# A change to a kernel

A Trainium2 kernel in Tile for eight cores. Each change is traced through the code before it is run; then its result is given, and at the end why.

## The inputs

From the reference program:

~~~python
D_MODEL = 1024
BATCH = 1
SEQ = 1024
DEPTH = 1
A_GROUPS = 4
A_GROUP_CH = 128
A_CHUNK = 128
A_WIDTH = A_GROUPS * A_GROUP_CH
B_HEADS = 4
B_HEAD_DIM = 128
B_CONV = 4
B_CHUNK = 64
B_WIDTH = B_HEADS * B_HEAD_DIM
C_PATTERNS = ((128, 1), (512, 4), (2048, 16))
C_GROUPS = 3
C_HEADS = 4
C_HEAD_DIM = 128
C_BLOCK = 128
C_WIDTH = C_HEADS * C_HEAD_DIM
C_QK_W = C_GROUPS * C_WIDTH
REL_BUCKETS = 32
REL_MAX_DIST = 2048
N_BRANCH = 3
BRANCH_W = 512
N_IN = 2 * A_WIDTH + 4 * B_WIDTH + 2 * B_HEADS + 2 * C_QK_W + C_WIDTH + N_BRANCH * D_MODEL
MOE_GROUPS = 4
MOE_EXPERTS_PER_GROUP = 8
MOE_EXPERTS = MOE_GROUPS * MOE_EXPERTS_PER_GROUP
MOE_TOPK = 2
MOE_FF = 512
MOE_BLOCK = 128
EPS = 1e-6
kernel_name = 'hybrid_gated_parallel_mixers_hier_moe'
~~~

The reference program's inputs, by name, type and shape, before any split over the cores:

~~~text
x: bfloat16 [1, 1024, 1024]
norm_mix_g: bfloat16 [1, 1024]
w_in: bfloat16 [1, 1024, 9736]
a_ln_g: bfloat16 [1, 512]
a_ln_b: bfloat16 [1, 512]
a_w_s: bfloat16 [1, 4, 128, 128]
a_b_s: bfloat16 [1, 4, 128]
b_conv_w: bfloat16 [1, 4, 1536]
b_a_log: bfloat16 [1, 4]
b_dt_bias: bfloat16 [1, 4]
b_norm_g: bfloat16 [1, 128]
rel_bias: bfloat16 [32, 12]
w_branch: bfloat16 [1, 3, 512, 1024]
w_out: bfloat16 [1, 1024, 1024]
norm_ffn_g: bfloat16 [1, 1024]
w_group: bfloat16 [1, 1024, 4]
w_expert: bfloat16 [1, 1024, 32]
w1: bfloat16 [1, 32, 1024, 512]
w3: bfloat16 [1, 32, 1024, 512]
w2: bfloat16 [1, 32, 512, 1024]
final_norm_g: bfloat16 [1024]
~~~

## The kernel

This version passes the check below. Parts that the changes do not touch are left out, as marked.

~~~python
import math
import ml_dtypes
import numpy as np
import concourse.bass as bass
from concourse import mybir
from concourse.libnrt import PhysicalAddress
from concourse.replica_groups import get_dma_mask_from_physical, logical_to_physical_core_id
F = mybir.dt.float32
BF = mybir.dt.bfloat16
H = mybir.dt.float16
FR = mybir.dt.float32r
A = mybir.ActivationFunctionType
OP = mybir.AluOpType
AX = mybir.AxisListType
RG = [list(range(8))]
NEG = -30000.0
BIG = 1.0e30
def input_shard_spec():
    r8 = ("core_a", "core_b", "hbm")
    return {
        "w1": (None, r8, None, None),
        "w3": (None, r8, None, None),
        "w2": (None, r8, None, None),
    }
def _route_to_rank0(arm):
    rank = arm.logical % 8
    dst = logical_to_physical_core_id(arm.logical - rank, arm.node_id_4)
    pa = PhysicalAddress.from_phys(dst, node_id=arm.node_id_4)
    mask = get_dma_mask_from_physical(arm.pa.phys, dst)
    while bin(mask).count("1") > 8:
        mask &= mask - 1
    assert bin(mask).count("1") == 8 and pa.rid == arm.pa.rid
    return rank, {"pid": pa.pnc, "routing_id": pa.rid, "dma_engine_mask": mask}
def _bucket(dist):
    n = np.maximum(dist, 0)
    large = 16 + (np.log(np.maximum(n, 1) / 16) / math.log(2048 / 16) * 16).astype(np.int32)
    large = np.minimum(large, 31)
    return np.where(n < 16, n, large).astype(np.int32)
# ... lines 39 to 60 left out
def _consts():
    i = np.arange(128)
    same = (i[:, None] // 64) == (i[None, :] // 64)
    ident = np.eye(128)
# ... lines 65 to 70 left out
    rows = [
# ... lines 72 to 74 left out
        np.tile(i[None, :] + 1, (128, 1)),
# ... lines 76 to 84 left out
NCON = 11
RB0 = 60 * 1024
RC0 = RB0 + 76 * 1024
NBYTES = {F: 4, BF: 2, H: 2, FR: 4, mybir.dt.int32: 4}
class Region:
    def __init__(self, pool, base):
        self.pool, self.top, self.tags = pool, base, {}
    def reserve(self, key, size, bufs=1):
        self.tags[key] = [self.top, size, bufs, 0]
        self.top += size * bufs
    def tile(self, shape, dt, name=None, tag=None, bufs=1, size=None):
        n = NBYTES[dt]
        for d in shape[1:]:
            n *= d
        key = tag or name
        if key not in self.tags:
            slot = (max(n, size or 0) + 63) // 64 * 64
            self.tags[key] = [self.top, slot, bufs, 0]
            self.top += slot * bufs
        ent = self.tags[key]
        base, slot, bufs, cnt = ent
        assert n <= slot, (name, n, slot)
        ent[3] += 1
        return self.pool.tile(shape, dt, name=name, tag="%s_%d" % (key, cnt), offset=base + cnt % bufs * slot)
# ... lines 109 to 111 left out
def kernel(tc, ins, outs):
    nc = tc.nc
    V, S, G, T, Y = nc.vector, nc.scalar, nc.gpsimd, nc.tensor, nc.sync
# ... lines 115 to 141 left out
    scr = nc.dram_tensor("bias_scr", [4, 128, 640], BF)
    def mm(o, l, r, start=True, stop=True, chk=False):
        return T.matmul(o, l, r, start=start, stop=stop, skip_group_check=chk)
    def rsqrt_col(dst, src, eps):
        G.tensor_scalar(dst, src, eps, None, OP.add)
        n = dst.shape[0]
        G.tensor_tensor(dst, dst, neghalf[:n, 0:1].to_broadcast(list(dst.shape)), OP.pow)
    from contextlib import ExitStack
    with ExitStack() as es:
        p0 = es.enter_context(tc.sbuf_pool(name="p0", bufs=1))
        ps = [es.enter_context(tc.psum_pool(name="ps", bufs=1))]
        def pj(shape=(128, 512), dt=F, name="pj"):
            return ps[0].tile(list(shape), dt, tag="pj", bufs=3, name=name)
        def sm(shape=(128, 512), dt=F, name="sm"):
            return ps[0].tile(list(shape), dt, tag="sm", bufs=3, name=name)
        def ga(shape=(128, 512), dt=F, name="ga"):
            return ps[0].tile(list(shape), dt, tag="ga", bufs=2, name=name)
        pm_ = es.enter_context(tc.sbuf_pool(name="pm", bufs=1))
        pA = Region(pm_, 0)
        hc = pA.tile([128, 8, 1024], H, tag="hc", name="hc")
# ... lines 162 to 168 left out
        xB = [p1.tile([128, 1024], BF, name="xB%d" % n, tag="s%d" % n) for n in range(4)]
        for n in range(4):
            Y.dma_start(out=xB[n][:], in_=x[bass.ds(pp * 512 + n * 128, 128), :])
        identb = p0.tile([128, 128], BF, name="identb")
        S.dma_start(out=identb[:], in_=idb_d[:])
        xh = p1.tile([16, 1024], BF, tag="sa2", name="xh")
        S.dma_start(out=xh[:], in_=x[bass.ds(spid % 2 * 496, 16), :])
        con = p0.tile([128, NC0, 128], F, name="con")
        Y.dma_start(out=con[:, 0, :], in_=con_d[:][:, 0, :])
        gm = p0.tile([128, 8], BF, name="gm")
        Y.dma_start(out=gm[:], in_=ins["norm_mix_g"][0].rearrange("(k p) -> p k", p=128))
        per = p0.tile([128, 4], F, name="per")
        Y.dma_start(out=per[:], in_=per_d[:][bass.ds(pid, 1)].rearrange("o a b -> (o a) b"))
        cnm = p1.tile([128, NCON - NC0, 128], F, name="cnm")
        wB = p1.tile([128, 4, 8, 128], BF, tag="wB", name="wB")
        wBv = w_in[:, 1024:3072].rearrange("(k p) (j h c) -> p j k h c", p=128, j=4, h=4)
        wba8 = p1.tile([128, 8, 8], BF, name="wba8")
        def load_wB(j):
            Y.dma_start(
                out=wB[:, j], in_=wBv[:, j, :, bass.ds(hh, 1), :].rearrange("p k o c -> p k (o c)")
            )
        load_wB(1)
        load_wB(0)
        Y.dma_start(out=wba8[:], in_=w_in[:, 3072:3080].rearrange("(k p) c -> p k c", p=128))
        cwb = p1.tile([128, 3, 4], BF, name="cwb")
        cwv = ins["b_conv_w"][0].rearrange("q (j h c) -> c j h q", j=3, h=4)
        def load_cw(j):
            Y.dma_start(out=cwb[:, j, :], in_=cwv[:, j, bass.ds(hh, 1), :].rearrange("c o q -> c (o q)"))
# ... lines 197 to 200 left out
        Y.dma_start(out=cnm[:], in_=con_d[:][:, NC0:NCON, :])
        sc8 = p0.tile([128, 2, 4], BF, name="sc8")
        Y.dma_start(out=sc8[:, 0, :], in_=ins["b_a_log"][0:1, :].to_broadcast([128, 4]))
        Y.dma_start(out=sc8[:, 1, :], in_=ins["b_dt_bias"][0:1, :].to_broadcast([128, 4]))
        load_wB(3)
        Y.dma_start(out=con[:, 1:NC0, :], in_=con_d[:][:, 1:NC0, :])
        ngb = p0.tile([128, 1], BF, name="ngb")
        Y.dma_start(out=ngb[:], in_=ins["b_norm_g"][0].rearrange("(p o) -> p o", o=1))
        wCb = pA.tile([128, 4, 8, 128], BF, tag="wst", bufs=4, name="wCb")
        wCa = pA.tile([128, 4, 8, 128], BF, tag="wst", bufs=4, name="wCa")
        wvu = [pA.tile([128, 8, 512], BF, tag="wst", bufs=4, name="wvu%d" % q) for q in range(2)]
# ... lines 212 to 214 left out
        def ld_C(j):
            src = wCv[:, :, bass.ds(hh, 1), :] if j == 6 else wCq[:, j, :, bass.ds(hh, 1), :]
            return Y.dma_start(out=wC[j], in_=src.rearrange("p k o c -> p k (o c)"))
        for j in (6, 3, 4):
            lastw = ld_C(j)
        def load_wC():
            grd0 = p0.tile([1, 16], H, name="grd0")
            with tc.issue_after(lastw.ins):
                g_ = Y.dma_start(out=grd0[:], in_=ohn[0:1, 0, 0:16])
            with tc.issue_after(g_.ins):
                for j in (5, 0, 1, 2):
                    l_ = ld_C(j)
            for q, c0 in enumerate((512, 0)):
                with tc.issue_after(l_.ins):
                    l_ = Y.dma_start(out=wvu[q][:], in_=w_in[:, c0:c0 + 512].rearrange("(k p) c -> p k c", p=128))
        yd = [nc.dram_tensor("yd%d" % q, [1152, 512], BF) for q in range(2)]
        hd = nc.dram_tensor("h2_all", [1024, 1024], BF)
        rbb = pc.tile([32, 12], BF, name="rbb")
        Y.dma_start(out=rbb[:], in_=ins["rel_bias"][:, :])
        btab = pc.tile([33, 4, 640], BF, tag="lg", bufs=2, name="btab", size=5632)
        Y.dma_start(out=btab[:].rearrange("p a c -> p (a c)"), in_=bt_d[:][bass.ds(pp, 1)].rearrange("o a b -> (o a) b"))
        neghalf = p0.tile([128, 1], F, name="neghalf")
        V.memset(neghalf[:], -0.5)
        epst = p0.tile([128, 1], F, name="epst")
        V.memset(epst[:], 4e-6)
        ident = con[:, C_ID, :]
        gmf = p0.tile([128, 8], F, name="gmf")
        V.tensor_copy(gmf[:], gm[:])
        onesf = p0.tile([128, 128], F, name="onesf")
        G.memset(onesf[:], 1.0)
        onesr = p0.tile([128, 128], FR, name="onesr")
# ... lines 246 to 248 left out
        hi = p1.tile([128, 8, 528], BF, tag="hi", name="hi")
        lo = p1.tile([128, 8, 528], BF, tag="lo", name="lo")
        ss5 = p0.tile([128, 5], F, name="ss5")
        V.memset(ss5[:], 1.0)
        jnk = [p1.tile([128, 1024], BF, name="jnk%d" % q, tag="sq", bufs=2) for q in range(2)]
        pxt = [t(shape=(128, 2, 512), dt=BF, name="pxt") for t in (pj, pj, pj, sm)]
        def stat(n):
            if n % 2:
                V.tensor_tensor_reduce(
                    out=jnk[1][:], in0=xB[n][:], in1=xB[n][:], scale=1.0 / 1024, scalar=0.0,
                    op0=OP.mult, op1=OP.add, accum_out=ss5[:, n:n + 1],
                )
            else:
                S.activation(jnk[0][:], xB[n][:], A.Square, scale=1.0 / 32, accum_out=ss5[:, n:n + 1])
# ... lines 263 to 280 left out
        rs5 = p0.tile([128, 5], F, name="rs5")
        G.tensor_tensor(rs5[:], ss5[:], neghalf[:, 0:1].to_broadcast([128, 5]), OP.pow)
        ssh = p0.tile([16, 1], F, name="ssh")
# ... lines 284 to 287 left out
        rsb = p1.tile([128, 528], F, name="rsb")
# ... lines 289 to 292 left out
        ohi = pc.tile([128, 8, 128], BF, name="ohi")
        olo = pc.tile([128, 8, 128], BF, name="olo")
        ohn = pc.tile([128, 8, 128], H, name="ohn")
# ... lines 296 to 301 left out
        phs = p1.tile([128, 8, 16], F, tag="xh", name="phs")
# ... lines 303 to 305 left out
        rso = p0.tile([128, 2], F, name="rso")
# ... lines 307 to 316 left out
        cw = p1.tile([128, 3, 4], F, name="cw")
        with tc.issue_after(anc.ins):
            V.tensor_copy(cw[:, 0:2], cwb[:, 0:2])
        wba = p1.tile([128, 8, 2], BF, name="wba")
# ... lines 321 to 325 left out
        ab = p0.tile([128, 2], F, name="ab")
# ... lines 327 to 329 left out
        silu2 = p1.tile([128, 3, 512], F, name="silu2")
        zs = p1.tile([128, 512], F, name="zs")
        def b_proj(js, ps_):
            prs_ = [ps_(name="pr") for j in js]
            for k in range(8):
                for j, pr in zip(js, prs_):
                    mm(pr[:], wB[:, j, k, :], hi[:, k, 16:528], k == 0, False)
                    mm(pr[:], wB[:, j, k, :], lo[:, k, 16:528], False, k == 7)
            return prs_
        def b_conv(j, pr):
# ... lines 340 to 343 left out
            raw = p1.tile([128, 528], F, tag="raw", bufs=2, name="raw")
# ... lines 345 to 350 left out
            acc = p1.tile([128, 512], F, tag="acc", bufs=2, name="acc")
# ... lines 352 to 356 left out
            th = p1.tile([128, 512], F, tag="th", bufs=2, name="th")
# ... lines 358 to 369 left out
        pbs = p1.tile([128, 4, 2], F, name="pbs")
        V.tensor_tensor(pbs[:], pba[:], rs5[:, 0:4].unsqueeze(2).to_broadcast([128, 4, 2]), OP.mult)
        sp = p1.tile([128, 4], F, name="sp")
        S.activation(sp[:], pbs[:, :, 1], A.Softplus, bias=ab[:, 1:2])
        ea = p1.tile([128, 1], F, name="ea")
        S.activation(ea[:], ab[:, 0:1], A.Exp)
        gg = p1.tile([128, 4], F, name="gg")
        V.tensor_scalar(gg[:], sp[:], ea[:], -1.0, OP.mult, OP.mult)
        be = p1.tile([128, 4], F, name="be")
# ... lines 379 to 383 left out
        for j in (1, 0):
            sq = p1.tile([128, 512], FR, tag="sq", bufs=2, name="sq")
# ... lines 386 to 388 left out
            rts[j] = p1.tile([128, 512], F, tag="rt", bufs=2, name="rt")
# ... lines 390 to 399 left out
        kT = silu2[:, 1, :]
        def blk(ap, n):
            return ap[:, n * 128:(n + 1) * 128]
        pgc = sm((128, 2, 4), name="pgc")
        mm(pgc[:, 0, :], cnm[:, C_U, :], gg[:])
        mm(pgc[:, 1, :], cnm[:, C_SAME, :], gg[:])
        gc = p1.tile([128, 4], F, name="gc")
        V.tensor_copy(gc[:], pgc[:, 0, :])
        ed = p1.tile([128, 4], F, name="ed")
        V.tensor_tensor(ed[:], pgc[:, 1, :], gc[:], OP.subtract)
        S.activation(ed[:], ed[:], A.Exp)
        egc = p1.tile([128, 4], F, name="egc")
# ... lines 412 to 415 left out
        DT = p1.tile([128, 512], F, tag="raw", bufs=2, name="DT")
        DN = p1.tile([128, 512], F, tag="raw", bufs=2, name="DN")
# ... lines 418 to 422 left out
        qd = p1.tile([128, 512], F, tag="sa2", name="qd")
# ... lines 424 to 428 left out
        egl = p1.tile([128, 8], F, name="egl")
# ... lines 430 to 433 left out
        L = p1.tile([128, 512], F, tag="s0", name="L")
        for n in range(4):
            lastL = V.scalar_tensor_tensor(blk(L, n), blk(pkk, n), be[:, n:n + 1], blk(DN, n), OP.mult, OP.mult)
        LT = p1.tile([128, 512], F, tag="s1", name="LT")
# ... lines 438 to 444 left out
        at = p1.tile([128, 512], F, tag="th", bufs=2, name="at")
        V.scalar_tensor_tensor(at[:], pkq[:], 128.0 ** -0.5, DT[:], OP.mult, OP.mult)
        def v4(ap):
            return ap.rearrange("p (n c) -> p n c", n=4)
        bdb = cnm[:, C_BD:C_BD + 1, :].to_broadcast([128, 4, 128])
        id4 = con[:, C_ID:C_ID + 1, :].to_broadcast([128, 4, 128])
        X = p1.tile([128, 512], H, tag="s2", name="X")
        XT = p1.tile([128, 512], H, tag="s3", name="XT")
        V.tensor_tensor(v4(X[:]), v4(L[:]), bdb, OP.mult)
        V.tensor_tensor(v4(XT[:]), v4(LT[:]), bdb, OP.mult)
        NN = p1.tile([128, 512], H, name="NN")
        G.tensor_tensor(NN[:], L[:], X[:], OP.subtract)
        R = p1.tile([128, 512], H, tag="acc", bufs=2, name="R")
        V.tensor_tensor(v4(R[:]), id4, v4(XT[:]), OP.subtract)
        def sqmm(l, r, name):
            p = sm(name=name)
            for n in range(4):
                mm(blk(p, n), blk(l, n), blk(r, n))
            return p
        def h16(tag, name):
            return p1.tile([128, 512], H, tag=tag, bufs=2, name=name)
        Xp, XTp = X, XT
        for rnd in range(3):
# ... lines 468 to 475 left out
            Rn = p1.tile([128, 512], H, tag="acc", bufs=2, name="Rn")
            V.tensor_tensor(Rn[:], R[:], prr[:], OP.add)
            R = Rn
# ... lines 479 to 482 left out
        QT = h16("XTn", "QT")
        S.activation(QT[:], pq1[:], A.Copy)
        pq0 = sqmm(R, NN, "pq0")
        Q = h16("Xn", "Q")
# ... lines 487 to 490 left out
        ZT = h16("Xn", "ZT")
# ... lines 492 to 499 left out
        th = p1.tile([128, 512], F, tag="sq", bufs=2, name="thz")
# ... lines 501 to 504 left out
        ng = p1.tile([128, 1], F, name="ng")
# ... lines 506 to 513 left out
        big1 = p1.tile([128, 2, 4, 256], F, tag="hi", name="big1")
        big2 = p1.tile([128, 2, 4, 256], F, tag="lo", name="big2")
        big3 = p1.tile([128, 2, 8, 128], F, tag="wB", name="big3")
# ... lines 517 to 519 left out
        bh = p1.tile([128, 4], F, name="bh")
        V.tensor_scalar(bh[:], be[:], 0.5, None, OP.mult)
        bg = p1.tile([128, 4], F, name="bg")
# ... lines 523 to 528 left out
        def pairs(lhs, rhs_, out_):
            for half in range(2):
                py = sm((128, 2, 256), name="py")
                for q in range(2):
                    n = half * 2 + q
                    mm(py[:, q, :], blk(lhs, n), rhs_[:, n, :])
                out_(slice(half * 2, half * 2 + 2), py)
        rh16 = p1.tile([128, 4, 256], H, tag="rt", bufs=2, name="rh16")
        yy16 = p1.tile([128, 4, 256], H, tag="rt", bufs=2, name="yy16")
        V.tensor_copy(rh16[:, 0:2], rhs[:, 0:2])
        G.tensor_copy(rh16[:, 2:4], rhs[:, 2:4])
        def to16(hs, py):
            (S.activation(yy16[:, hs, :], py[:], A.Copy) if hs.start else V.tensor_copy(yy16[:, hs, :], py[:]))
        def first(hs, py):
            V.tensor_copy(ya_[:, hs, :], py[:])
            G.tensor_tensor(y0[:, hs, :], rhs[:, hs, :], ya_[:, hs, :], OP.subtract)
        def resid(hs, py):
            V.tensor_tensor(rh16[:, hs, :], y0[:, hs, :], py[:], OP.subtract)
        def correct(hs, py):
            V.tensor_tensor(ya_[:, hs, :], ya_[:, hs, :], py[:], OP.add)
# ... lines 549 to 565 left out
        st = p1.tile([128, 9, 128], F, tag="silu2", name="st")
        gp = p1.tile([128, 8, 128], F, tag="hi", name="gp")
        gq = p1.tile([128, 512], F, tag="raw", bufs=2, name="gq")
# ... lines 569 to 599 left out
        osb = p1.tile([128, 512], F, tag="acc", bufs=2, name="osb")
        with tc.issue_after(pre_op2.ins):
            S.activation(osb[:], po[:], A.Copy)
        sq = p1.tile([128, 512], FR, tag="sq", bufs=2, name="sqo")
# ... lines 604 to 607 left out
        rt = p1.tile([128, 512], F, tag="raw", bufs=2, name="rto")
        eps6 = p0.tile([128, 1], F, name="eps6")
# ... lines 610 to 613 left out
        ysnd = p1.tile([128, 4, 2, 256], H, tag="wB", name="ysnd")
        for s_ in range(2):
            S.activation(ysnd[:, :, s_, 0:128], v4(osb[:]), A.Copy)
            ysop = V.tensor_tensor(ysnd[:, :, s_, 128:256], v4(osb[:]), ysnd[:, :, s_, 0:128], OP.subtract)
        yrb = p0.tile([128, 8, 256], H, name="yrb")
# ... lines 619 to 626 left out
        def toks(k, other, s0=0, s1=2, h0=0, h1=4):
            q_ = (1 - tq) if other else tq
            return hcv[:, s0:s1, h0:h1, k, :, bass.ds(q_, 1)].rearrange("p s h i o -> p s h (i o)")
        def ew(t, src):
            return Y.dma_start(out=t[:], in_=src.rearrange("(k p) c -> p k c", p=128))
        lastd = None
        def after(fn):
            nonlocal lastd
            if lastd is None:
                lastd = fn()
                return
            with tc.issue_after(lastd.ins):
                lastd = fn()
        wgt = [None] * 6
        def ld_g(j):
            def f():
                wgt[j] = pA.tile([128, 8, 512], BF, tag="wst", bufs=4, name="wg%d" % j)
                return ew(wgt[j], w_in[:, 6664 + j * 512:7176 + j * 512])
            return f
        rbf = pc.tile([33, 3], BF, name="rbf")
# ... lines 647 to 651 left out
        brow = pc.tile([128, 4, 640], BF, tag="lg", bufs=2, name="brow")
# ... lines 653 to 657 left out
        bias = pc.tile([128, 1408], BF, name="bias")
        def ld_bias():
            after(lambda: Y.dma_start(out=scr[:, :, :].rearrange("a p c -> p a c"), in_=brow[:]))
            for a, (lo_, wd, o0) in enumerate(((256, 256, 0), (256, 256, 256), (128, 384, 512), (0, 512, 896))):
                sk = scr[a].rearrange("p c -> (p c)")[127:127 + 128 * 639].rearrange("(i w) -> i w", w=639)
                after(lambda: Y.dma_start(out=bias[:, o0:o0 + wd], in_=sk[:, lo_:lo_ + wd]))
        qTc = pc.tile([128, 3, 512], BF, name="qTc")
        kTc = pc.tile([128, 2048], BF, name="kTc")
        vt = pc.tile([128, 8, 128], BF, name="vt")
        vT = pc.tile([128, 2, 512], BF, name="vT")
# ... lines 668 to 670 left out
        kx = pm_.tile([128, 8, 512], BF, name="kx", offset=pA.top)
        vx = pm_.tile([128, 8, 512], BF, name="vx", offset=pbase)
        def c_proj(dst, wi, sc_):
            pq = pj(name="pq")
            for k in range(8):
                mm(pq[:], wC[wi][:, k, :], toks(k, 0), k == 0, k == 7)
            return S.activation(dst, pq[:], A.Copy, scale=sc_)
        c_proj(vT[:, 0, :], 6, 1.0)
        c_proj(kTc[:, 0:512], 3, 1.0)
        with tc.collective(replica_groups=RG, shared_outs=[vx[:], kx[:]], sems=2, stream="c") as cc:
# ... lines 681 to 683 left out
            ]
            cc.wait_inc(cc.sems[0], incs[0], acquire=[vx[:]])
            cc.wait_inc(cc.sems[1], incs[1], acquire=[kx[:]])
        for dst, wi, sc_ in (
            (kTc[:, 1024:1536], 4, 1.0), (kTc[:, 1536:2048], 5, 1.0),
# ... lines 689 to 702 left out
        ycs = p0.tile([128, 8, 64], BF, name="ycs")
        def att_logits(b):
# ... lines 705 to 718 left out
            lg = pc.tile([128, 1408], F, tag="lg", bufs=2, name="lg")
            mx = pc.tile([128, 4], F, tag="mx", bufs=2, name="mx")
# ... lines 721 to 732 left out
        def att_soft(b, m0, m1, w0, w1_, w2_, lg, mx, secs):
            nm = pc.tile([128, 1], F, tag="nm", bufs=2, name="nm")
            V.tensor_reduce(nm[:], mx[:], AX.X, OP.max)
            V.tensor_scalar(nm[:], nm[:], -1.0, None, OP.mult)
            P = pc.tile([128, 1408], BF, tag="P", bufs=2, name="P")
            dn = pc.tile([128, 4], F, tag="dn", bufs=2, name="dn")
            for si, (o0, wd, pin) in enumerate(secs):
                S.activation(P[:, o0:o0 + wd], lg[:, o0:o0 + wd], A.Exp, bias=nm[:], accum_out=dn[:, si:si + 1])
            rd = pc.tile([128, 1], F, tag="rd", bufs=2, name="rd")
            V.tensor_reduce(rd[:], dn[:], AX.X, OP.add)
            V.reciprocal(rd[:], rd[:])
            Pn = pc.tile([128, 6, 128], BF, tag="Pn", bufs=2, name="Pn")
# ... lines 745 to 750 left out
        def att_out(b, m0, Pn):
            slots = [(m, m) for m in range(b + 1)] + [(4 + m - m0, 4 + m) for m in range(m0, b + 1)]
            ptp = pj((128, 6, 128), BF, name="ptp")
            PT = pc.tile([128, 6, 128], BF, tag="PT", bufs=2, name="PT")
# ... lines 755 to 772 left out
        ycr = p0.tile([128, 8, 64], BF, name="ycr")
# ... lines 774 to 777 left out
        lng = pc.tile([128, 2, 512], BF, name="lng")
        Y.dma_start(out=lng[:, 0, :], in_=ins["a_ln_g"][0:1, :].to_broadcast([128, 512]))
        Y.dma_start(out=lng[:, 1, :], in_=ins["a_ln_b"][0:1, :].to_broadcast([128, 512]))
        wsb = pc.tile([128, 4, 128], BF, name="wsb")
        Y.dma_start(out=wsb[:], in_=ins["a_w_s"][0].rearrange("g t s -> t g s"))
        bsb = pc.tile([128, 4], BF, name="bsb")
        Y.dma_start(out=bsb[:], in_=ins["a_b_s"][0].rearrange("g t -> t g"))
        def lo_pass(p, lhs, src, k0, last):
            for q in range(4):
                mm(p, lhs[:, k0 + q, :], src[:, q, :], False, last and q == 3)
        def own_proj(c0, name, w=None, single=False):
            p = ga(name=name)
            if single:
                for k in range(8):
                    mm(p[:], ohn[:, k, :], w[:, k, :], k == 0, k == 7)
                return p
            for k in range(8):
                mm(p[:], ohi[:, k, :], w[:, k, :], k == 0, False)
            for q in range(2):
                lo_pass(p[:], olo, w[:, 4 * q:4 * q + 4, :], 4 * q, q == 1)
            return p
        bsf = pc.tile([128, 4], F, name="bsf")
# ... lines 800 to 802 left out
        vv = pc.tile([128, 512], F, name="vv")
        S.activation(vv[:], pvv[:], A.Gelu_apprx_tanh, scale=rso[:, 0:1])
        puu = own_proj(0, "puu", wvu[1])
        uu = pc.tile([128, 512], F, name="uu")
        S.activation(uu[:], puu[:], A.Gelu_apprx_tanh, scale=rso[:, 0:1])
        bst = pc.tile([128, 6], F, name="bst")
        V.bn_stats(bst[:], vv[:])
        mv = pc.tile([128, 2], F, name="mv")
        V.bn_aggr(mv[:], bst[:])
        rsv = pc.tile([128, 1], F, name="rsv")
# ... lines 813 to 816 left out
        gt = pA.tile([128, 3, 1024], F, tag="gt", name="gt")
        zt = p0.tile([128, 256], BF, name="zt")
        G.memset(zt[:], 0.0)
        def zero(q):
            return lambda: Y.dma_start(
                out=yd[q][:, :].rearrange("(p k) f -> p (k f)", p=128).rearrange("p (k f) -> p k f", f=256),
                in_=zt[:].unsqueeze(1).to_broadcast([128, 18, 256]),
            )
        pw = Region(pm_, RB0)
        hcx = Region(pm_, 0)
        w1s, w3s, w2s = [None] * 4, [None] * 4, [None] * 4
        for t_, nm_, e_ in (
            (w1s, "w1", 0), (w3s, "w3", 0), (w1s, "w1", 1), (w3s, "w3", 1), (w2s, "w2", 0), (w2s, "w2", 1),
            (w1s, "w1", 2), (w3s, "w3", 2), (w2s, "w2", 2), (w1s, "w1", 3), (w3s, "w3", 3), (w2s, "w2", 3),
        ):
            t_[e_] = (hcx if e_ == 0 and nm_ != "w2" else pw).tile(
                [128, 4, 1024] if nm_ == "w2" else [128, 8, 512], BF, name="%ss%d" % (nm_, e_)
            )
        def ld_e(t, nm, e):
            return lambda: ew(t[e], ins[nm][0, e])
        def ld_wbr(b):
            def f():
                wbrt[b] = pA.tile([128, 4, 1024], BF, tag="wst", bufs=4, name="wbr%d" % b)
                return ew(wbrt[b], ins["w_branch"][0, b])
            return f
# ... lines 842 to 858 left out
        def gate(j):
            ge = ExitStack()
            if j >= 1:
                ge.enter_context(tc.issue_after(pomm.ins))
            pg = own_proj(6664 + j * 512, "pg", wgt[j], single=j >= 4)
            ge.close()
            with tc.issue_after(rtx.ins):
             S.activation(
                gt[:, j // 2, (j % 2) * 512:(j % 2 + 1) * 512], pg[:], A.Tanh, scale=0.5 if j >= 4 else rso[:, 1:2]
            )
# ... lines 869 to 873 left out
        wsT = pc.tile([128, 4, 128], F, name="wsT")
# ... lines 875 to 884 left out
        yah = p0.tile([128, 4, 128], H, name="yah")
        yal = p0.tile([128, 4, 128], H, name="yal")
# ... lines 887 to 890 left out
        wbrA = wbrt[0]
        for hf in range(2):
            cs = slice(hf * 512, (hf + 1) * 512)
            bra = ga(name="bra")
            for k in range(4):
                mm(bra[:], yah[:, k, :], wbrA[:, k, cs], k == 0, False)
            lo_pass(bra[:], yal, wbrA[:, :, cs], 0, True)
            V.scalar_tensor_tensor(gt[:, 0, cs], gt[:, 0, cs], 1.0, bra[:], OP.add, OP.mult)
        pl = Region(pm_, pw.top)
        gfb = pl.tile([128, 1024], BF, name="gfb")
        gob = pl.tile([128, 1024], BF, name="gob")
        wr = pl.tile([128, 8, 36], BF, name="wr")
        xo = pl.tile([128, 1024], BF, name="xo")
        rc = pl.tile([128, 8, 4, 3], H, name="rc")
        c2 = p0.tile([128, 2], F, name="c2")
        Y.dma_start(out=c2[:], in_=c2_d[:])
        gfc = p0.tile([128, 8], BF, name="gfc")
        Y.dma_start(out=gfc[:], in_=ins["norm_ffn_g"][0].rearrange("(k p) -> p k", p=128))
        wos = [None, None]
        def ld_wos(b):
            def f():
                wos[b] = pA.tile([128, 4, 1024], BF, tag="wst", bufs=4, name="wos%d" % b)
                return ew(wos[b], ins["w_out"][0, b * 512:(b + 1) * 512])
            return f
        after(ld_wos(0))
        after(ld_wos(1))
        wbr = wbrt
        after(lambda: Y.dma_start(out=xo[:], in_=x[bass.ds((pp * 4 + hh) * 128, 128), :]))
        after(lambda: Y.dma_start(out=wr[:, :, 0:4], in_=ins["w_group"][0].rearrange("(k p) c -> p k c", p=128)))
        after(lambda: Y.dma_start(out=wr[:, :, 4:36], in_=ins["w_expert"][0].rearrange("(k p) c -> p k c", p=128)))
        after(lambda: Y.dma_start(out=gfb[:], in_=ins["norm_ffn_g"][0:1, :].to_broadcast([128, 1024])))
        after(lambda: Y.dma_start(out=rc[:], in_=rc_d[:]))
        after(lambda: Y.dma_start(out=gob[:], in_=ins["final_norm_g"].rearrange("(o d) -> o d", o=1).to_broadcast([128, 1024])))
        for nm, t, e in (("w2", w2s, 0), ("w2", w2s, 1), ("w1", w1s, 2)):
            after(ld_e(t, nm, e))
        yc = pl.tile([128, 4, 128], BF, tag="hd", bufs=4, name="yc")
        for q in range(2):
# ... lines 928 to 930 left out
            )
        for hf in range(2):
            cs = slice(hf * 512, (hf + 1) * 512)
            brc = ga(name="brc")
# ... lines 935 to 938 left out
        yb = pl.tile([128, 4, 256], H, tag="xT", bufs=2, name="yb")
# ... lines 940 to 943 left out
        mh = pl.tile([128, 8, 128], H, tag="xT", bufs=2, name="mh")
        ml = pl.tile([128, 8, 128], H, name="ml")
        for hf in range(2):
# ... lines 947 to 959 left out
        x2 = pl.tile([128, 1024], F, name="x2")
        h2T = pl.tile([128, 8, 128], F, name="h2T")
        jk = pl.tile([128, 1024], BF, tag="th_", name="jk")
        xg = pl.tile([128, 1024], F, name="xg")
        ss2 = p0.tile([128, 2], F, name="ss2")
        for hf in range(2):
# ... lines 966 to 979 left out
        rs2 = p0.tile([128, 1], F, name="rs2")
        V.tensor_scalar(rs2[:], ss2[:, 0:1], ss2[:, 1:2], 1e-6, OP.add, OP.add)
        G.tensor_tensor(rs2[:], rs2[:], neghalf[:], OP.pow)
        h2b = pl.tile([128, 1024], BF, name="h2b")
        S.activation(h2b[:, 0:512], xg[:, 0:512], A.Copy, scale=rs2[:])
        V.tensor_scalar(h2b[:, 512:1024], xg[:, 512:1024], rs2[:], None, OP.mult)
        wrf = pl.tile([128, 8, 36], F, name="wrf")
# ... lines 987 to 990 left out
        gmx = p0.tile([128, 1], F, name="gmx")
        V.tensor_reduce(gmx[:], plg[:, 0:4], AX.X, OP.max)
        oh = p0.tile([128, 4], F, name="oh")
        V.tensor_scalar(oh[:], plg[:, 0:4], gmx[:], None, OP.is_equal)
        sel4 = p0.tile([128, 4, 8], F, name="sel4")
# ... lines 996 to 998 left out
        sel = p0.tile([128, 8], F, name="sel")
        V.tensor_reduce(sel[:], sel4[:].rearrange("p g e -> p e g"), AX.X, OP.add)
        t8 = p0.tile([128, 8], F, name="t8")
        V.max(t8[:], sel[:])
        ngx = p0.tile([128, 2], F, name="ngx")
        V.tensor_scalar(ngx[:, 0:1], gmx[:], rs2[:], -1.0, OP.mult, OP.mult)
        V.tensor_scalar(ngx[:, 1:2], t8[:, 0:1], rs2[:], -1.0, OP.mult, OP.mult)
        eg = p0.tile([128, 4], F, name="eg")
        den = p0.tile([128, 1], F, name="den")
        S.activation(eg[:], plg[:, 0:4], A.Exp, scale=rs2[:], bias=ngx[:, 0:1], accum_out=den[:])
        e8 = p0.tile([128, 8], F, name="e8")
        S.activation(e8[:], sel[:], A.Exp, scale=rs2[:], bias=ngx[:, 1:2])
        g8 = p0.tile([128, 8], F, name="g8")
        V.scalar_tensor_tensor(g8[:], sel[:], t8[:, 1:2], e8[:], OP.is_ge, OP.mult)
        dd2 = p0.tile([128, 1], F, name="dd2")
# ... lines 1014 to 1016 left out
        gw = p0.tile([128, 4, 8], F, name="gw")
# ... lines 1018 to 1021 left out
        gall = pl.tile([128, 8, 32], F, tag="hd", bufs=4, name="gall")
        hdv = hd[:, :].rearrange("(r p) f -> p r f", p=128)
        with tc.collective(replica_groups=RG, shared_outs=[hd[:, :], gall[:]], sems=3) as cc:
# ... lines 1025 to 1030 left out
            i2 = cc.remote_dma_broadcast_einops(
                hdv[:, :, 512:1024], h2b[:, 512:1024], remote_sem=cc.sems[2], repeat="R p f -> S p R f"
            )
            cc.wait_inc(cc.sems[1], i1, acquire=[gall[:]])
            cc.wait_inc(cc.sems[0], i0, acquire=[hd[:, :]])
            cc.wait_inc(cc.sems[2], i2, acquire=[hd[:, :]])
        tri16 = p0.tile([128, 2, 128], BF, name="tri16")
        with tc.issue_after(lastL.ins):
            V.tensor_copy(tri16[:], con[:, C_TRI:C_TRI + 2, :])
        itx = pl.tile([128, 128, 8], H, name="itx")
        G.tensor_copy(itx[:], con[:, C_IOTA, :].unsqueeze(2).to_broadcast([128, 128, 8]))
        gmy = gall[:, :, bass.ds(vpid * 4, 4)]
        msk = p0.tile([128, 4, 8], BF, name="msk")
        V.tensor_scalar(msk[:], gmy.rearrange("p j e -> p e j"), 0.0, None, OP.is_gt)
        pcu = ga((128, 4, 8), name="pcu")
        mm(pcu[:], tri16[:, 0, :], msk[:], True, False)
        for d in range(1, 8):
            mm(pcu[:, :, d:8], tri16[:, 1, :], msk[:, :, 0:8 - d], False, d == 7)
        pos = p0.tile([128, 4, 8], H, name="pos")
        V.scalar_tensor_tensor(pos[:], pcu[:], 1.0, msk[:], OP.add, OP.mult)
        V.tensor_copy(rc[:, :, :, 2], gmy)
        pct = ga((128, 4), name="pct")
        for j in range(8):
            mm(pct[:], tri16[:, 1, :], msk[:, :, j], j == 0, j == 7)
        mxc = p0.tile([128, 1], F, name="mxc")
        mxi = p0.tile([128, 1], mybir.dt.int32, name="mxi")
        Sm = pA.tile([128, 4, 128, 8], H, tag="wst", bufs=4, name="Sm")
        def gather(e, q=None):
            V.tensor_tensor(Sm[:, e], itx[:], pos[:, e:e + 1, :].to_broadcast([128, 128, 8]), OP.is_equal)
            psl = sm((128, 3), name="psl")
            for j in range(8):
                mm(psl[:], Sm[:, e, :, j], rc[:, j, e, :], j == 0, j == 7)
            gii = p0.tile([128, 2], mybir.dt.int32, tag="gii", bufs=4, name="gii")
            V.tensor_copy(gii[:, 0:1], psl[:, 0:1])
            dum = p0.tile([128, 1], F, tag="dum", bufs=4, name="dum")
            V.tensor_scalar(dum[:], psl[:, 0:1], c2[:, 0:1], None, OP.add)
            V.scalar_tensor_tensor(gii[:, 1:2], psl[:, 1:2], c2[:, 1:2], dum[:], OP.mult, OP.add)
            slg = p0.tile([128, 1], F, tag="slg", bufs=4, name="slg")
            V.tensor_copy(slg[:], psl[:, 2:3])
            xe = pl.tile([128, 1024], BF, tag="xe", bufs=4, name="xe")
            G.indirect_dma_start(xe[:], None, hd[:, :], bass.IndirectOffsetOnAxis(ap=gii[:, 0:1], axis=0))
            return xe, gii, slg
        def hidden(e, xe):
            pst = sm((128, 8, 128), BF, name="pst")
            for k in range(8):
                T.transpose(pst[:, k, :], xe[:, k * 128:(k + 1) * 128], identb[:])
            xt_ = pl.tile([128, 8, 128], BF, tag="xT", bufs=2, name="xT")
            V.tensor_copy(xt_[:, 0:4], pst[:, 0:4])
            S.activation(xt_[:, 4:8], pst[:, 4:8], A.Copy)
            ph1, ph3 = pj((128, 4, 128), name="ph1"), pj((128, 4, 128), name="ph3")
            for ph_, w in ((ph1, w1s[e]), (ph3, w3s[e])):
                for f in range(4):
                    fs = slice(f * 128, (f + 1) * 128)
                    for k in range(8):
                        mm(ph_[:, f, :], w[:, k, fs], xt_[:, k, :], k == 0, k == 7)
            th_ = pl.tile([128, 4, 128], F, tag="th_", name="th_")
            S.activation(th_[:], ph1[:], A.Tanh, scale=0.5)
            V.scalar_tensor_tensor(th_[:], th_[:], 1.0, ph1[:], OP.add, OP.mult)
            hd_ = pl.tile([128, 4, 128], BF, tag="hd", bufs=4, name="hd")
            V.scalar_tensor_tensor(hd_[:], th_[:], 0.5, ph3[:], OP.mult, OP.mult)
            return hd_
        def outp(e, hd_, gii, slg, q):
            py_ = ga(name="py_")
            for f in range(4):
                mm(py_[:], hd_[:, f, :], w2s[e][:, f, q * 512:(q + 1) * 512], f == 0, f == 3)
            ye = pl.tile([128, 512], BF, tag="ye", bufs=4, name="ye")
            S.activation(ye[:], py_[:], A.Copy, scale=slg[:])
            G.indirect_dma_start(
                yd[q][:, :], bass.IndirectOffsetOnAxis(ap=gii[:, 1:2], axis=0), ye[:], None, compute_op=OP.add
            )
        gs_ = [gather(e) for e in range(4)]
        grd = p0.tile([1, 16], BF, name="grd")
        after(lambda: Y.dma_start(out=grd[:], in_=gs_[3][0][0:1, 0:16]))
        for nm, t, e in (("w3", w3s, 2), ("w2", w2s, 2), ("w1", w1s, 3), ("w3", w3s, 3), ("w2", w2s, 3)):
            after(ld_e(t, nm, e))
        V.tensor_reduce(mxc[:], pct[:], AX.X, OP.max)
        V.tensor_copy(mxi[:], mxc[:])
        cnt = nc.values_load(mxi[0:1, 0:1], min_val=0, max_val=1024)
        hds = []
        for e in range(4):
            hds.append(hidden(e, gs_[e][0]))
            for q in range(2):
                outp(e, hds[e], gs_[e][1], gs_[e][2], q)
        def more(rd_):
            with tc.If(cnt > 128 * rd_):
                V.tensor_scalar(pos[:], pos[:], -128.0, None, OP.add)
                for e in range(4):
                    xe, gii, slg = gather(e)
                    h_ = hidden(e, xe)
                    for q in range(2):
                        outp(e, h_, gii, slg, q)
                if rd_ < 7:
                    more(rd_ + 1)
        more(1)
        yin = [pA.tile([128, 8, 512], BF, tag="wst", bufs=4, name="yin%d" % q) for q in range(2)]
        with tc.collective(replica_groups=RG, shared_outs=[yin[0][:], yin[1][:]], sems=2) as cc:
            incs = [
                cc.remote_dma_broadcast_einops(
                    yin[q][:], yd[q][0:1024, :].rearrange("(s p) f -> p s f", p=128), remote_sem=cc.sems[q],
                    rearrange="R p S f -> S p R f",
# ... lines 1131 to 1133 left out
            for q in range(2):
                cc.wait_inc(cc.sems[q], incs[q], acquire=[yin[q][:]])
        oall = [pA.tile([128, 8, 512], BF, name="oall%d" % q, tag="wst", bufs=4) for q in range(2)]
        for q in range(2):
            V.memset(oall[q][:], 0.0)
        ssf = p0.tile([128, 2], F, name="ssf")
        of = [pl.tile([128, 512], BF, tag="ye", bufs=4, name="of%d" % q) for q in range(2)]
        for hf in range(2):
            cs = slice(hf * 512, (hf + 1) * 512)
            pf = pj(name="pf")
            for r in range(8):
                mm(pf[:], identb[:], yin[hf][:, r, :], r == 0, r == 7)
            V.tensor_tensor(x2[:, cs], x2[:, cs], pf[:], OP.add)
            S.activation(of[hf][:], x2[:, cs], A.Square, scale=1.0 / 32, accum_out=ssf[:, hf:hf + 1])
        rsf = p0.tile([128, 1], F, name="rsf")
        V.tensor_scalar(rsf[:], ssf[:, 0:1], ssf[:, 1:2], 1e-6, OP.add, OP.add)
        G.tensor_tensor(rsf[:], rsf[:], neghalf[:], OP.pow)
        for q in range(2):
            cs = slice(q * 512, (q + 1) * 512)
            V.scalar_tensor_tensor(of[q][:], x2[:, cs], rsf[:], gob[:, cs], OP.mult, OP.mult)
        with tc.collective(replica_groups=RG, shared_outs=[oall[0][:], oall[1][:]], sems=2) as cc:
            for arm in tc.SwitchCoreId([mybir.EngineType.Pool], n=128):
                rank, to = _route_to_rank0(arm)
                for q in range(2):
                    cc.remote_dma(oall[q][:, rank, :], of[q][:], remote_sem=cc.sems[q], **to)
                if rank == 0:
                    for q in range(2):
                        cc.wait_inc(cc.sems[q], 64, acquire=[oall[q][:]])
        for q in range(2):
            for s_ in range(2):
                Y.dma_start(
                    out=out[s_ * 512:(s_ + 1) * 512, q * 512:(q + 1) * 512].rearrange("(h p) d -> p h d", p=128),
                    in_=oall[q][:].rearrange("p (h s) d -> p s h d", s=2)[:, s_],
                )
~~~

## The check

Each version is built for the chip and then run in the instruction-level simulator with its race detector on. The run must end, and the outputs must be finite and agree with the reference within bounds. A version can fail by a data race, a semaphore race, a deadlock, NaN or inf, wrong values, a read of memory that it has not written, or a refusal by the build. The simulator fills memory that was never written with NaN and refuses most reads of bytes that still belong to an earlier tile. Tile gives a tile its slot at its first write; tiles of one tag take their slots in the order in which the code first writes them, while other ready work may be reordered; a deadlock over slots is found when the kernel is built. The race detector takes semaphore waits and drains, with what follows from them, as order. Queue order serves between TensorE's matmuls and transposes, except in the row-tile case below; on another engine it does not order a compute instruction's write after an earlier compute instruction's read, whatever the distance. It also counts as data races, when nothing orders them, two engines on one PSUM bank and 32-partition quadrant, reads included; two matmuls from different row tiles of one tiling mode into one bank and quadrant; and two Pool instructions in which different Q7 cores both read or both write the same 16 partitions, the cores being counted from each operand's start partition. A wait on an engine's compute instruction covers its earlier compute instructions. Most reads of SBUF or PSUM bytes last written under another tensor's name are refused, padding included.

## Change 1, to the kernel above

~~~diff
--- before.py
+++ after.py
@@ -227,7 +227,7 @@
             for q, c0 in enumerate((512, 0)):
                 with tc.issue_after(l_.ins):
                     l_ = Y.dma_start(out=wvu[q][:], in_=w_in[:, c0:c0 + 512].rearrange("(k p) c -> p k c", p=128))
-        yd = [nc.dram_tensor("yd%d" % q, [1152, 512], BF) for q in range(2)]
+        yd = nc.dram_tensor("yd", [1152, 1024], BF)
         hd = nc.dram_tensor("h2_all", [1024, 1024], BF)
         rbb = pc.tile([32, 12], BF, name="rbb")
         Y.dma_start(out=rbb[:], in_=ins["rel_bias"][:, :])
@@ -819,8 +819,8 @@
         G.memset(zt[:], 0.0)
         def zero(q):
             return lambda: Y.dma_start(
-                out=yd[q][:, :].rearrange("(p k) f -> p (k f)", p=128).rearrange("p (k f) -> p k f", f=256),
-                in_=zt[:].unsqueeze(1).to_broadcast([128, 18, 256]),
+                out=yd[q * 576:(q + 1) * 576, :].rearrange("(p k) f -> p (k f)", p=64).rearrange("p (k f) -> p k f", f=256),
+                in_=zt[:64].unsqueeze(1).to_broadcast([64, 36, 256]),
             )
         pw = Region(pm_, RB0)
         hcx = Region(pm_, 0)
@@ -898,7 +898,9 @@
             V.scalar_tensor_tensor(gt[:, 0, cs], gt[:, 0, cs], 1.0, bra[:], OP.add, OP.mult)
         pl = Region(pm_, pw.top)
         gfb = pl.tile([128, 1024], BF, name="gfb")
-        gob = pl.tile([128, 1024], BF, name="gob")
+        gob = pl.tile([128, 512], BF, name="gob")
+        esel = pl.tile([128, 2, 2, 64, 2], F, name="esel")
+        pair = pl.tile([128, 64, 2], F, name="pair")
         wr = pl.tile([128, 8, 36], BF, name="wr")
         xo = pl.tile([128, 1024], BF, name="xo")
         rc = pl.tile([128, 8, 4, 3], H, name="rc")
@@ -920,7 +922,12 @@
         after(lambda: Y.dma_start(out=wr[:, :, 4:36], in_=ins["w_expert"][0].rearrange("(k p) c -> p k c", p=128)))
         after(lambda: Y.dma_start(out=gfb[:], in_=ins["norm_ffn_g"][0:1, :].to_broadcast([128, 1024])))
         after(lambda: Y.dma_start(out=rc[:], in_=rc_d[:]))
-        after(lambda: Y.dma_start(out=gob[:], in_=ins["final_norm_g"].rearrange("(o d) -> o d", o=1).to_broadcast([128, 1024])))
+        after(
+            lambda: Y.dma_start(
+                out=gob[:],
+                in_=ins["final_norm_g"].rearrange("(o c f) -> o c f", o=1, c=2).to_broadcast([64, 2, 512]),
+            )
+        )
         for nm, t, e in (("w2", w2s, 0), ("w2", w2s, 1), ("w1", w1s, 2)):
             after(ld_e(t, nm, e))
         yc = pl.tile([128, 4, 128], BF, tag="hd", bufs=4, name="yc")
@@ -1038,6 +1045,13 @@
         with tc.issue_after(lastL.ins):
             V.tensor_copy(tri16[:], con[:, C_TRI:C_TRI + 2, :])
         itx = pl.tile([128, 128, 8], H, name="itx")
+        G.memset(esel[:], 0.0)
+        for h_ in range(2):
+            for c_ in range(2):
+                G.tensor_copy(esel[:, h_, c_, :, c_], ident[:, h_ * 64:(h_ + 1) * 64])
+        idp = ident.rearrange("p (t c) -> p t c", c=2)
+        for c_ in range(2):
+            G.tensor_tensor(pair[:, :, c_], idp[:, :, 0], idp[:, :, 1], OP.add)
         G.tensor_copy(itx[:], con[:, C_IOTA, :].unsqueeze(2).to_broadcast([128, 128, 8]))
         gmy = gall[:, :, bass.ds(vpid * 4, 4)]
         msk = p0.tile([128, 4, 8], BF, name="msk")
@@ -1056,7 +1070,8 @@
         mxi = p0.tile([128, 1], mybir.dt.int32, name="mxi")
         Sm = pA.tile([128, 4, 128, 8], H, tag="wst", bufs=4, name="Sm")
         def gather(e, q=None):
-            V.tensor_tensor(Sm[:, e], itx[:], pos[:, e:e + 1, :].to_broadcast([128, 128, 8]), OP.is_equal)
+            q = pos[:, e:e + 1, :] if q is None else q
+            V.tensor_tensor(Sm[:, e], itx[:], q.to_broadcast([128, 128, 8]), OP.is_equal)
             psl = sm((128, 3), name="psl")
             for j in range(8):
                 mm(psl[:], Sm[:, e, :, j], rc[:, j, e, :], j == 0, j == 7)
@@ -1089,14 +1104,19 @@
             hd_ = pl.tile([128, 4, 128], BF, tag="hd", bufs=4, name="hd")
             V.scalar_tensor_tensor(hd_[:], th_[:], 0.5, ph3[:], OP.mult, OP.mult)
             return hd_
-        def outp(e, hd_, gii, slg, q):
-            py_ = ga(name="py_")
-            for f in range(4):
-                mm(py_[:], hd_[:, f, :], w2s[e][:, f, q * 512:(q + 1) * 512], f == 0, f == 3)
-            ye = pl.tile([128, 512], BF, tag="ye", bufs=4, name="ye")
-            S.activation(ye[:], py_[:], A.Copy, scale=slg[:])
+        def outp(e, hd_, gii, slg):
+            ye = pl.tile([128, 1024], BF, tag="ye", bufs=2, name="ye")
+            for q in range(2):
+                qs_ = slice(q * 512, (q + 1) * 512)
+                py_ = ga(name="py_")
+                for f in range(4):
+                    mm(py_[:], hd_[:, f, :], w2s[e][:, f, qs_], f == 0, f == 3)
+                if q:
+                    V.tensor_scalar(ye[:, qs_], py_[:], slg[:], None, OP.mult)
+                else:
+                    S.activation(ye[:, qs_], py_[:], A.Copy, scale=slg[:])
             G.indirect_dma_start(
-                yd[q][:, :], bass.IndirectOffsetOnAxis(ap=gii[:, 1:2], axis=0), ye[:], None, compute_op=OP.add
+                yd[:, :], bass.IndirectOffsetOnAxis(ap=gii[:, 1:2], axis=0), ye[:], None, compute_op=OP.add
             )
         gs_ = [gather(e) for e in range(4)]
         grd = p0.tile([1, 16], BF, name="grd")
@@ -1106,28 +1126,24 @@
         V.tensor_reduce(mxc[:], pct[:], AX.X, OP.max)
         V.tensor_copy(mxi[:], mxc[:])
         cnt = nc.values_load(mxi[0:1, 0:1], min_val=0, max_val=1024)
-        hds = []
-        for e in range(4):
-            hds.append(hidden(e, gs_[e][0]))
-            for q in range(2):
-                outp(e, hds[e], gs_[e][1], gs_[e][2], q)
         def more(rd_):
             with tc.If(cnt > 128 * rd_):
-                V.tensor_scalar(pos[:], pos[:], -128.0, None, OP.add)
                 for e in range(4):
-                    xe, gii, slg = gather(e)
-                    h_ = hidden(e, xe)
-                    for q in range(2):
-                        outp(e, h_, gii, slg, q)
+                    V.tensor_scalar(posr[:], pos[:, e], -128.0 * rd_, None, OP.add)
+                    xe, gii, slg = gather(e, posr[:].unsqueeze(1))
+                    outp(e, hidden(e, xe), gii, slg)
                 if rd_ < 7:
                     more(rd_ + 1)
+        posr = p0.tile([128, 8], H, name="posr")
         more(1)
+        for e in range(4):
+            outp(e, hidden(e, gs_[e][0]), gs_[e][1], gs_[e][2])
         yin = [pA.tile([128, 8, 512], BF, tag="wst", bufs=4, name="yin%d" % q) for q in range(2)]
+        ydv = yd[0:1024, :].rearrange("t (c f) -> (t c) f", c=2).rearrange("(s h p) f -> h p s f", h=2, p=128)
         with tc.collective(replica_groups=RG, shared_outs=[yin[0][:], yin[1][:]], sems=2) as cc:
             incs = [
                 cc.remote_dma_broadcast_einops(
-                    yin[q][:], yd[q][0:1024, :].rearrange("(s p) f -> p s f", p=128), remote_sem=cc.sems[q],
-                    rearrange="R p S f -> S p R f",
+                    yin[q][:], ydv[q], remote_sem=cc.sems[q], rearrange="R p S f -> S p R f"
                 )
                 for q in range(2)
             ]
@@ -1136,21 +1152,23 @@
         oall = [pA.tile([128, 8, 512], BF, name="oall%d" % q, tag="wst", bufs=4) for q in range(2)]
         for q in range(2):
             V.memset(oall[q][:], 0.0)
-        ssf = p0.tile([128, 2], F, name="ssf")
-        of = [pl.tile([128, 512], BF, tag="ye", bufs=4, name="of%d" % q) for q in range(2)]
-        for hf in range(2):
-            cs = slice(hf * 512, (hf + 1) * 512)
-            pf = pj(name="pf")
+        of = [pl.tile([128, 512], BF, name="of%d" % q) for q in range(2)]
+        pfs = [pj(name="pf") for q in range(2)]
+        for q in range(2):
+            for c in range(2):
+                mm(pfs[q][:], esel[:, q, c].rearrange("p t c -> p (t c)"), x2[:, c * 512:(c + 1) * 512], c == 0, False)
+        for q in range(2):
+            pf = pfs[q]
             for r in range(8):
-                mm(pf[:], identb[:], yin[hf][:, r, :], r == 0, r == 7)
-            V.tensor_tensor(x2[:, cs], x2[:, cs], pf[:], OP.add)
-            S.activation(of[hf][:], x2[:, cs], A.Square, scale=1.0 / 32, accum_out=ssf[:, hf:hf + 1])
-        rsf = p0.tile([128, 1], F, name="rsf")
-        V.tensor_scalar(rsf[:], ssf[:, 0:1], ssf[:, 1:2], 1e-6, OP.add, OP.add)
-        G.tensor_tensor(rsf[:], rsf[:], neghalf[:], OP.pow)
-        for q in range(2):
-            cs = slice(q * 512, (q + 1) * 512)
-            V.scalar_tensor_tensor(of[q][:], x2[:, cs], rsf[:], gob[:, cs], OP.mult, OP.mult)
+                mm(pf[:], identb[:], yin[q][:, r, :], False, r == 7)
+            ssf = p0.tile([128, 1], F, name="ssf%d" % q)
+            S.activation(of[q][:], pf[:], A.Square, scale=1.0 / 32, accum_out=ssf[:])
+            pss = sm((128, 1), name="pss")
+            mm(pss[:], pair[:].rearrange("p t c -> p (t c)"), ssf[:])
+            rsf = p0.tile([128, 1], F, name="rsf%d" % q)
+            V.tensor_scalar(rsf[:], pss[:], 1e-6, None, OP.add)
+            G.tensor_tensor(rsf[:], rsf[:], neghalf[:], OP.pow)
+            V.scalar_tensor_tensor(of[q][:], pf[:], rsf[:], gob[:], OP.mult, OP.mult)
         with tc.collective(replica_groups=RG, shared_outs=[oall[0][:], oall[1][:]], sems=2) as cc:
             for arm in tc.SwitchCoreId([mybir.EngineType.Pool], n=128):
                 rank, to = _route_to_rank0(arm)
@@ -1162,6 +1180,7 @@
         for q in range(2):
             for s_ in range(2):
                 Y.dma_start(
-                    out=out[s_ * 512:(s_ + 1) * 512, q * 512:(q + 1) * 512].rearrange("(h p) d -> p h d", p=128),
-                    in_=oall[q][:].rearrange("p (h s) d -> p s h d", s=2)[:, s_],
+                    out=out[s_ * 512:(s_ + 1) * 512, :].rearrange("t (c f) -> (t c) f", c=2).rearrange(
+                        "(r h p) f -> h p r f", h=2, p=128)[q],
+                    in_=oall[q][:].rearrange("p (r s) f -> p s r f", s=2)[:, s_],
                 )
~~~

### Trace

1. The hunks in order:
 - `yd` becomes one DRAM tensor [1152,1024].
 - `zero(q)` clears 576 rows from 64 partitions.
 - `gob` shrinks to [128,512]; `esel` [128,2,2,64,2] and `pair` [128,64,2] are new in `pl`.
 - `gob` is loaded from a [64,2,512] broadcast.
 - GpSimd builds `esel` and `pair`.
 - `gather` takes an optional position operand `q`.
 - `outp` handles both halves: `ye` [128,1024], 2 buffers, two `ga` tiles, one scatter-add.
 - The first-round `hidden`/`outp` loop moves behind `more(1)`; `posr` is new.
 - `ydv` re-views `yd` for the exchange.
 - The final norm works on half-rows: two `pj` tiles, one `sm` `pss` for each half, `ssf0/1`, `rsf0/1`, and `of0/1` untied from tag `ye`.
 - The output stores are re-indexed.

2. Zeroing. For q=0, rows 0..575 hold 576·1024 = 589824 elements; over 64 partitions that is 9216 = 36·256. q=1 covers rows 576..1151. All 1152 rows are cleared, from `zt`, which `G.memset(zt[:], 0.0)` writes. Closed by the count.

3. `gob`. The output is [128,512] and the source [64,2,512]; both have 65536 elements, and in row order partition 2i+c takes half c. Does the builder accept unequal dimension lists with equal counts? The Trainium skill does not say, and the printed lines decide nothing. This stays a small open risk towards a refusal; the values, if accepted, are the wanted ones.

4. `esel` and `pair`. `esel[p,h,c,t,c']` is ident[p,64h+t] where c'=c, else 0 from the memset. Flattened column m=2t+c' selects row 64h+t of `x2` and half c. `pair[p,t,c]` is ident[p,2t]+ident[p,2t+1], so partitions 2t and 2t+1 are summed into both. All operands are SBUF, so the GpSimd ban on PSUM is respected. Pool-to-Pool dependencies get their waits from Tile. Fine.

5. Final norm for q=0, 1. `pfs[q]` opens with `c == 0` as start, adds c=1, then eight identity matmuls with start False, the last with stop. That is one group per [128,512] fp32 tile of 2048 bytes, one bank each; the two groups interleave in different banks. The PSUM page's warning about two open groups concerns the same bank, so it does not apply. `S.activation(of[q]...)` gives the sum over 512 columns divided by 1024, `pss` adds the two halves, and `rsf` is used per partition. ScalarE and VectorE both read `pf`; Tile orders them on the bank.

6. Row mapping. `ydv` row (t,c) is 2t+c = 256s+128h+p, so t = 128s+64h+p//2, matching `esel` half h=q. The stores use row 1024s_+256r+128q+p of the half-row view, and rank 2r+s, which is the old (h s) split. The mapping agrees.

7. Space in `pl`: `gob` −1024, `esel` +2048, `pair` +512, `of` +2048, and `ye` 4·1024 against 2·2048 unchanged. The growth is 3584 bytes. The total over p0 cannot be formed because `NC0` is not printed. Small.

8. `posr` is [128,8]; `posr[:].unsqueeze(1)` is [128,1,8], broadcast to [128,128,8]. `pos` is no longer changed, and −128·rd_ from the original equals the old repeated subtraction. It is defined before `more(1)` is called. Values are right.

9. `outp` itself: two `ga` tiles with 2 buffers, ScalarE evacuating q=0 and VectorE q=1 into disjoint halves of `ye`, then one scatter of 1024-wide rows with `gii[:, 1:2]`. A PSUM read with an SBUF write is legal on both engines. Fine in isolation.

10. The move of the first round. Before, each `gather(e)` result was consumed by `hidden` and `outp` ahead of `more(1)`. Now the order is `gs_ = [gather(e) for e in range(4)]`, then `more(1)`, then `outp(e, hidden(e, gs_[e][0]), gs_[e][1], gs_[e][2])`. Which tiles stay live across the If?
 - `gii`: `tag="gii", bufs=4`. The four first-round tiles fill slots 0..3, and their last reader is the scatter in `outp` after `more(1)`.
 - `slg`: `tag="slg", bufs=4`, last read by the `ye` evacuations after `more(1)`.
 - `xe`: `bufs=4` in the Region. Counts 1..4 take offsets 1, 2, 3, 0; their last reader is the transposes in `hidden`, after `more(1)`.

11. Inside `more(1)`, e=0: `gather` makes the fifth `gii`, first written by `V.tensor_copy(gii[:, 0:1], psl[:, 0:1])`. All four slots belong to first-round tiles. It needs the release of `gs_[0][1]`, which depends on all accessors, including the scatter behind the If. The fifth `xe`, count 5, has offset index 5 % 4 = 1, the bytes of `gs_[0][0]`, likewise unread so far. The e=1..3 trips and deeper rounds meet the same condition.

12. Can the first-round readers be moved ahead of the If to free the slots? The If is scheduled as one unit, with nothing outside interleaved, so they would have to run wholly before it. `hidden` begins with `pst = sm(...)`, a tile of tag `sm`, whose first write comes in code order after the `psl` and `pst` tiles of `more`. `ph1` of `pj` and `py_` of `ga` are likewise later in their tags. So `pst` of the first round waits for the If's `sm` tiles to be first written, the e=0 `pst` among them, whose transposes need the If's `xe`. That gather needs the `gii` and `xe` slots, which need first-round `outp` and `hidden`. The scatter is further held by the accumulations into `yd` inside the If. The cycle closes.

13. Does the run-time condition `cnt > 128 * rd_` help when the If is not taken? No: slots are assigned and releases ordered while the kernel is built, whatever `cnt` is. The removed loop carried exactly the releases that `more` relied on, and no buffer count was raised: `gii`, `dum`, `slg` and `xe` still have 4. `dum` is released within `gather`, so it alone does not block.

14. Weighing. The slot cycle of steps 10 to 12 occurs on every schedule and is met while Tile allocates slots. The `gob` shape is only a possible refusal, and the arithmetic, the PSUM groups and the row mapping hold. The forecast is a deadlock over the `gii` slots (with `slg` and `xe` in the same state), found at the build: the overflow rounds ask for a fifth tile while the four first-round ones wait for readers placed behind them.

Verdict before the run: it deadlocks (chance of passing: 5 in 100).

### Result

The version deadlocked.

~~~text
concourse.bass_interp.DeadlockException: Deadlock detected!
Tile oall1_5593 (needed by I-5595, InstMemset from kernel.py::1154) is waiting for a slot of tag 'wst_19' of pool 'pm' (bufs=1); live tiles on the bytes of that tag's free slots: Sm_1684.
Tile gii_1805 (needed by I-1793, BassTileConditionalBlock from kernel.py::1130) is waiting for a slot of tag 'gii' (without tag= or offset=, a tile's tag is its name) of pool 'p0' (bufs=4); all of that tag's slots are held by gii_1695, gii_1716, gii_1737, gii_1758.
If the tiles on a line above must be live at the same time, raise bufs= for their tag or give some of them another tag.
If tiles on the same bytes must be live at the same time, give one of them other bytes, for example with offset= or a larger ring window.
Core 0, ins I-5189, InstMatmult from kernel.py::1091 deadlocked waiting for instruction I-4605, InstMatmult from kernel.py::1091 to start in instruction I-5189
Core 0, ins I-5189, InstMatmult from kernel.py::1091 deadlocked waiting for instruction I-2180, InstMatmult from kernel.py::1091 to start in instruction I-5189
Core 0, ins I-5190, InstMatmult from kernel.py::1091 deadlocked waiting for instruction I-3150, InstMatmult fr
~~~

## Trying a fix

Steps 10 to 12 found it: gii_1805, needed by conditional block I-1793, waits while gii_1695, gii_1716, gii_1737 and gii_1758 hold all four slots. A repair must place their readers before more(1); raising bufs would also enlarge xe by 8192 bytes. The message is cut.

~~~diff
--- before.py
+++ after.py
@@ -1127,4 +1127,6 @@
         V.tensor_copy(mxi[:], mxc[:])
         cnt = nc.values_load(mxi[0:1, 0:1], min_val=0, max_val=1024)
+        for e in range(4):
+            outp(e, hidden(e, gs_[e][0]), gs_[e][1], gs_[e][2])
         def more(rd_):
             with tc.If(cnt > 128 * rd_):
@@ -1137,6 +1139,4 @@
         posr = p0.tile([128, 8], H, name="posr")
         more(1)
-        for e in range(4):
-            outp(e, hidden(e, gs_[e][0]), gs_[e][1], gs_[e][2])
         yin = [pA.tile([128, 8, 512], BF, tag="wst", bufs=4, name="yin%d" % q) for q in range(2)]
         ydv = yd[0:1024, :].rearrange("t (c f) -> (t c) f", c=2).rearrange("(s h p) f -> h p s f", h=2, p=128)
~~~

With the four first-round outp calls ahead of the If, gii, slg and xe can be released before the overflow gathers ask for slots, as in the passing kernel. Sm then ends too, so the oall1 line should vanish. The merged ye needs only its own scatter to finish. Remaining risks are the untested half-row norm, the 64-partition zeroing and the gob layout; their counts and mappings agree, so a pass is likely. Chance of passing: 85 in 100.

The patched version passed the check.

The pass confirms that the patch cures the slot cycle and that the `gob` load builds; the patched version was not run on a chip. It gives up one part of the change, the first round behind `more(1)`. Two claims were too strong: "must place their readers before more(1)", since separate tags for the overflow tiles of `gii`, `slg` and `xe` would also remove the wait, and "8192 bytes", which is the cost of going from four `xe` buffers to eight; one more costs 2048. Eight would not be enough for `xe` either: its offset goes round by `cnt % bufs`, so count 8, the first gather of the second overflow round, would again take the bytes of `gs_[0][0]`. No hunk was tested alone.

## Why change 1 failed

Tile releases a slot only after the last use of its tile, and an If is scheduled as one unit. An If that asks for a tag whose slots are all held by tiles read only behind it, by readers that cannot run ahead of the If (step 12), therefore can never start. The first rule is Tile's; the count of four is the code's.

In the passing kernel the first-round loop stood before `more(1)`: `hidden` and `outp` had made the last reads of `gii`, `slg` and `xe` before the If asked for them again.

On a chip. The build stops while the instructions are being ordered, so no program exists and nothing reaches a chip.

The trace in hindsight. The forecast was right, and steps 10 to 12 decided it.

Step 10 is false in "Counts 1..4 take offsets 1, 2, 3, 0", and step 11 in "count 5, has offset index 5 % 4 = 1". `base, slot, bufs, cnt = ent` is unpacked before `ent[3] += 1`, so the counts are 0 to 3 with offsets 0, 1, 2, 3, and the fifth `xe` has count 4 and index 4 % 4 = 0. The bytes are still those of `gs_[0][0]`, so the conclusion stands.

Step 3's doubt over the `gob` load is settled by the patched version, which passed with that load unchanged. Step 7 left the space total open; the patched version fits with the same sizes.

To carry over. When the consumers of tiles made before a Tile If are moved behind it, check whether the If allocates from the same tags: with every slot held by tiles read only afterwards, the consumers can go back in front, or the If needs slots that those tiles do not hold, from tags of its own or from more buffers. Where offsets go round by count, added buffers help only if no tile of the If comes round to bytes that are still held.
